# A change to a kernel

A Trainium2 kernel in Tile. Each change is traced through the code before it is run; then its result is given, and at the end why.

## The inputs

From the reference program:

~~~python
D_MODEL = 1024
BATCH = 1
SEQ = 512
DEPTH = 2
DEC_BATCH = 1
DEC_SEQ = 512
PAST_LEN = 128
RET_WIDTH = D_MODEL // 2
RET_HEADS = 4
RET_HEAD_DIM = RET_WIDTH // RET_HEADS
HY_WIDTH = D_MODEL // 4
POOL_WIDTH = D_MODEL // 4
POOL_GROUPS = 4
POOL_GROUP_DIM = POOL_WIDTH // POOL_GROUPS
POOL_WINDOWS = (2, 4, 8, 16)
IN_WIDTH = 4 * RET_WIDTH + 3 * HY_WIDTH + POOL_WIDTH
CHUNK = 128
ROPE_THETA = 10000.0
HY_ORDER = 2
HY_EMB_BANDS = 16
HY_EMB_DIM = 1 + 2 * HY_EMB_BANDS
HY_FILTER_HIDDEN = 64
HY_MIN_DECAY = math.log(1e-2) / 1.5
HY_MAX_DECAY = math.log(1e-2) / 0.3
D_FF = 2816
PLE_DIM = 256
EPS = 1e-6
kernel_name = "hybrid_retention_hyena_pool_encoder"
~~~

The reference program's inputs, by name, type and shape:

~~~text
x_prompt: float32 [1, 512, 1024]
x_sample: float32 [1, 512, 1024]
p_prompt: float32 [2, 1, 512, 256]
p_sample: float32 [2, 1, 512, 256]
norm_mix: float32 [2, 1024]
w_in: float32 [2, 1024, 3072]
ret_decay_fwd: float32 [2, 4]
ret_decay_bwd: float32 [2, 4]
ret_gn: float32 [2, 512]
hy_short_conv: float32 [2, 3, 768]
hy_w1: float32 [2, 33, 64]
hy_b1: float32 [2, 64]
hy_freq: float32 [2, 64]
hy_w2: float32 [2, 64, 64]
hy_b2: float32 [2, 64]
hy_w3: float32 [2, 64, 1024]
hy_bias: float32 [2, 2, 256]
pool_w: float32 [2, 4, 64, 64]
pool_scale: float32 [2, 256]
w_out: float32 [2, 1024, 1024]
norm_ffn: float32 [2, 1024]
ffn_w_up: float32 [2, 1024, 5632]
ffn_conv: float32 [2, 3, 2816]
ffn_w_down: float32 [2, 2816, 1024]
ple_w: float32 [2, 256, 1024]
ple_gate_w: float32 [2, 1024, 1024]
ple_norm: float32 [2, 1024]
norm_final: float32 [1024]
~~~

## The kernel

This version passes the check below. Parts that the changes do not touch are left out, as marked.

~~~python
from contextlib import ExitStack
import numpy as np
import concourse.bass as bass
import concourse.tile as tile
from concourse import mybir
from concourse._compat import with_exitstack
F32 = mybir.dt.float32
F16 = mybir.dt.float16
ACTF = mybir.ActivationFunctionType
ALU = mybir.AluOpType
PSUM = bass.MemoryType.PSUM
DRAM = bass.MemoryType.DRAM
T = 512
DM = 1024
NB = DM // 128
DEPTH = 2
HEADS = 4
DFF = 2816
NPAIR = DFF // 128
PARTS = [(0, 6), (6, 12), (12, 17), (17, 22)]
HYW = 256
EPS = 1e-6
WS = 64.0
QS = 8.0
PS = 8.0
VS = 4.0
MIXS = 16.0
FFS = 8.0
RS = 64.0
LAG = 5
PLAIN = 3
EARLY = "pl1"
LAT = {
    "cs": (0.9, 8.0),
    "h": (0.0, 8.0),
    "hb": (0.0, 13.0),
    "pool": (0.0, 11.0),
    "fold": (0.0, 6.0),
    "tok": (0.9, 4.0),
    "spec": (0, 10.0),
    "inv": (0, 8.0),
    "qk": (0.0, 5.0),
    "pt": (2.6, 8.0),
    "ov": (2.6, 3.0),
    "mixr": (0.0, 3.5),
    "x": (0, 3.0),
    "act": (0, 2.5),
    "xs": (0.0, 1.0),
    "e": (0.0, 3.0),
    "xf": (0.0, 4.0),
    "tot": (9.0, 9.0),
    "rec": (12.0, 20.0),
    "sin": (8.0, 11.0),
}
AHEAD = 21.0
WBUFS = 9
V_NMIX, V_NFFN, V_PLE, V_GN, V_HYC, V_FC, V_PSC, V_LGF, V_LGB, V_END = 0, 8, 16, 24, 28, 46, 112, 114, 118, 122
def tile_order():
    names = ["v00", "v01", "v10", "v11"]
    for h, more in enumerate((["hy0", "hy1", "hy2", "hy3"], ["hy4", "hy5", "pl0"], ["pl1"], [])):
        names += [f"q{h}", f"k{h}", f"g{h}"] + more
    names += [f"o{m}" for m in range(NB)]
    for j in range(PLAIN):
        names += [f"fg{j}", f"fu{j}"]
    tiles, steps = list(names), list(names)
    for j in range(PLAIN, NPAIR):
        tiles += [f"fg{j}", f"fu{j}"]
        seven = [f"f{j}.{q}" for q in range(7)]
        if j == PLAIN:
            steps += seven
        else:
            last = steps.pop(cut)
            steps[cut:cut] = [seven[0], last, seven[1], seven[2]]
            steps += seven[3:]
        cut = len(steps) - 1
        for t, (a, b) in enumerate(PARTS):
            if j == b - 1:
                ds = [f"d{t}_{m}" for m in range(NB)]
                tiles += ds
                steps += ds
    more = ["p0", "p1"] + [f"s{m}" for m in range(NB)]
    return tiles + more, steps + more
def step_time(name):
    if "." in name:
        return 2.58
    if name[0] == "d":
        a, b = PARTS[int(name[1])]
        return 1.29 * (b - a)
    return 10.3
TILES, STEPS = tile_order()
TILE_AT = {n: i for i, n in enumerate(TILES)}
STEP_AT = {n: i for i, n in enumerate(STEPS)}
NT, NS = len(TILES), len(STEPS)
class Trunk:
    def __init__(self, ctx, tc, io, dbg=None, depth=DEPTH):
        self.tc, self.nc, self.io, self.dbg, self.depth = tc, tc.nc, io, dbg or {}, depth
        pool = lambda name, bufs, **k: ctx.enter_context(tc.tile_pool(name=name, bufs=bufs, **k))
        self.cp = pool("const", 1)
        self.wr = pool("wraw", 4)
        self.wp = pool("wsplit", WBUFS)
        self.gp = pool("gen", 64)
        self.pp = pool("pad", 4)
        self.dp = pool("decay", 2)
        self.sp = pool("stat", 12)
        self.ps = pool("psum", 8, space=PSUM)
        self.dr = pool("dram", 1, space=DRAM)
        self.wt = {}
        self.plan_weights()
    def g(self, shape=(128, T), dt=F32, name="g"):
        return self.gp.tile(list(shape), dt, tag="g", name=name)
    def bank(self, shape=(128, T), dt=F32, name="ps"):
        return self.ps.tile(list(shape), dt, tag="ps", name=name)
    def act(self, out, in_, func=ACTF.Copy, **k):
        return self.nc.scalar.activation(out=out, in_=in_, func=func, **k)
    def stt(self, out, in0, scalar, in1, op0=ALU.mult, op1=ALU.add):
        return self.nc.vector.scalar_tensor_tensor(out=out, in0=in0, scalar=scalar, in1=in1, op0=op0, op1=op1)
    def tt(self, out, in0, in1, op, eng=None):
        return (eng or self.nc.vector).tensor_tensor(out=out, in0=in0, in1=in1, op=op)
    def ts(self, out, in0, s1, s2=None, op0=ALU.mult, op1=None, eng=None):
        k = {} if op1 is None else {"op1": op1}
        return (eng or self.nc.vector).tensor_scalar(out=out, in0=in0, scalar1=s1, scalar2=s2, op0=op0, **k)
    def load(self, out, in_):
        self.nc.sync.dma_start(out=out, in_=in_)
    def store(self, out, in_):
        self.nc.scalar.dma_start(out=out, in_=in_)
    def split(self, hi, lo, src, scale=1.0):
        self.act(hi, src, scale=scale)
        if isinstance(scale, float) and scale == 1.0:
            self.tt(lo, src, hi, ALU.subtract)
        else:
            self.stt(lo, src, scale, hi, ALU.mult, ALU.subtract)
    def dump(self, name, ap):
        if name in self.dbg:
            self.nc.sync.dma_start(out=self.dbg[name], in_=ap)
    def plan_weights(self):
        self.pieces, self.need, self.at = [], [], []
        clock, wants = 0.0, []
        for i in range(self.depth * NS):
            l, name = divmod(i, NS)
            name = STEPS[name]
            j, _, q = name.partition(".")
            if not q:
                self.pieces.append((self.piece_tile, l, name))
                wants.append(self.pieces[-1])
            else:
                if q == "0":
                    at = len(self.pieces) - (5 if self.pieces[-1][0] == self.piece_pair else 0)
                    self.pieces.insert(at, (self.piece_load, l, j))
                    self.pieces += [(self.piece_pair, l, j, k) for k in range(7)]
                wants.append((self.piece_pair, l, j, (0, 2, 3, 4, 5, 6, 6)[int(q)]))
            self.at.append(clock)
            clock += step_time(name)
        where = {p[1:]: k for k, p in enumerate(self.pieces)}
        for w in wants:
            self.need.append(max(self.need[-1:] + [where[w[1:]] + 1]))
        self.wnext = 0
        self.live = []
    def room(self):
        here = min(self.pos)
        self.live = [u for u in self.live if u >= here]
        return len(self.live) < WBUFS
    def prep(self, i):
        while self.wnext < self.need[i]:
            assert self.room()
            self.piece()
        k = i
        while k + 1 < len(self.at):
            frm = min(self.pos) if "." in STEPS[(k + 1) % NS] else i
            if self.at[k + 1] > self.at[frm] + AHEAD:
                break
            k += 1
        while self.wnext < self.need[k] and self.room():
            self.piece()
    def piece(self):
        p = self.pieces[self.wnext]
        p[0](*p[1:])
        self.wnext += 1
    def wtile(self, l, last):
        self.live.append(l * NS + STEP_AT[last])
        return self.wp.tile([128, 2, 1024], F16, tag="wspl", name="wspl")
    def raw(self, l, name):
        n = 1024
        if name[0] == "d":
            a, b = PARTS[int(name[1])]
            n = (b - a) * 128
        raw = self.wr.tile([128, 1024], F32, tag="wraw", name="wraw")
        self.load(raw[:, :n], self.io["w"][l * NT + TILE_AT[name]][:, :n])
        return raw, n
    def piece_tile(self, l, name):
        raw, n = self.raw(l, name)
        spl = self.wtile(l, name)
        self.split(spl[:, 0, :n], spl[:, 1, :n], raw[:, :n], WS)
        self.wt[l, name] = spl
    def piece_load(self, l, j):
        self.wt[l, j] = [self.raw(l, "fg" + j[1:])[0], self.raw(l, "fu" + j[1:])[0]]
    def piece_pair(self, l, j, k):
        g, u = self.wt[l, j]
        a11, a12, a21, a22 = g[:, 0:512], g[:, 512:1024], u[:, 0:512], u[:, 512:1024]
        if k in (0, 1, 3, 5):
            self.wt[l, j, k] = self.wtile(l, f"{j}.{(1, 6, 3, 5)[(0, 1, 3, 5).index(k)]}")
        t, half, q, src = ((0, 0, 0, a11), (1, 0, 6, a22), (0, 1, 1, a22), (3, 0, 2, a12), (3, 1, 3, a11),
                           (5, 0, 4, a12), (5, 1, 5, a21))[k]
        gq = self.nc.gpsimd
        if k == 2:
            self.tt(a22, a21, a22, ALU.add, gq)
            self.tt(a21, a11, a21, ALU.subtract, gq)
        elif k == 4:
            self.tt(a11, a22, a11, ALU.subtract, gq)
        elif k == 5:
            self.tt(a12, a12, a11, ALU.subtract, gq)
        w = self.wt[l, j, t][:, :, half * 512:half * 512 + 512]
        self.split(w[:, 0], w[:, 1], src, WS)
        self.wt[l, f"{j}.{q}"] = w
    def weight(self, l, name, *ss):
        i = l * NS + STEP_AT[name]
        for s in ss:
            self.pos[s] = i
        self.prep(i)
        return self.wt[l, name]
    def mm3(self, out, w, xs, n=8, order=None):
        order = list(order or range(n))
        wv = w[:, :, 0:n * 128].rearrange("p l (k f) -> p l k f", k=n)
        for i, kb in enumerate(order):
            first, last = i == 0, i == len(order) - 1
            x = xs[kb]
            self.nc.tensor.matmul(out, wv[:, 0, kb, :], x[:, 0], start=first, stop=False)
            self.nc.tensor.matmul(out, wv[:, 0, kb, :], x[:, 1], start=False, stop=False)
            self.nc.tensor.matmul(out, wv[:, 1, kb, :], x[:, 0], start=False, stop=last)
    def pass3(self, out, lh, ll, rh, rl, first, last):
        self.nc.tensor.matmul(out, lh, rh, start=first, stop=False)
        self.nc.tensor.matmul(out, lh, rl, start=False, stop=False)
        self.nc.tensor.matmul(out, ll, rh, start=False, stop=last)
    def rsqrt(self, src, n, scale):
        st = lambda nm: self.sp.tile([128, 16], F32, tag="st", name=nm)[:, :n]
        t, y = st("t"), st("y")
        self.ts(t, src, scale, EPS, ALU.mult, ALU.add)
        self.tt(y, t, self.mhalf[:, :n], ALU.pow, self.nc.gpsimd)
        return y
    def sumsq(self, acc, x, scale=1.0, eng=None):
        sq = self.g(name="sq")
        self.act(sq, x, ACTF.Square, scale=scale)
        if acc is None:
            return sq
        new = self.g(name="acc")
        self.tt(new, acc, sq, ALU.add, eng)
        return new
    def load_first(self):
        nc, cp, io = self.nc, self.cp, self.io
        self.ident = cp.tile([128, 128], F32, name="ident")
        self.ident16 = cp.tile([128, 128], F16, name="ident16")
        self.ones = cp.tile([128, 128], F32, name="ones")
        nc.vector.memset(self.ones, 1.0)
        self.ones16 = cp.tile([128, 128], F16, name="ones16")
        nc.vector.memset(self.ones16, 1.0 / RS)
        self.mhalf = cp.tile([128, 4], F32, name="mhalf")
        nc.vector.memset(self.mhalf, -0.5)
        self.load(self.ident, io["ident"])
        nc.vector.tensor_copy(self.ident16, self.ident)
        self.rope = cp.tile([128, 2, T], F32, name="rope")
    def consts(self):
        nc, cp, io = self.nc, self.cp, self.io
        self.vec, self.fcw, self.hcw, self.pscale, self.gns = [], [], [], [], []
        for l in range(self.depth):
            v = cp.tile([128, V_END], F32, name=f"vec{l}")
            self.load(v, io["vec"][l])
            f = cp.tile([128, 108], F32, name=f"scaled{l}")
            self.ts(f[:, 0:18], v[:, V_HYC:V_HYC + 18], 1.0 / WS)
            self.ts(f[:, 18:84], v[:, V_FC:V_FC + 66], 1.0 / WS)
            self.ts(f[:, 84:86], v[:, V_PSC:V_PSC + 2], MIXS)
            self.ts(f[:, 86:90], v[:, V_GN:V_GN + 4], MIXS / (PS * VS))
            self.vec.append(v)
            self.hcw.append(f[:, 0:18])
            self.fcw.append(f[:, 18:84])
            self.pscale.append(f[:, 84:86])
            self.gns.append(f[:, 86:90])
        self.nfin = cp.tile([128, NB], F32, name="nfin")
        self.load(self.nfin, io["nfin"])
        self.ddec = self.dr.tile([self.depth, HEADS, 128, 896], F32, name="ddec")
        self.ksp = self.dr.tile([9, 128, T], F32, name="ksp")
        self.xsp = self.dr.tile([2, NB, 128, T], F32, name="xsp")
    def log_sigmoid(self, out, x, n):
        st = lambda nm: self.sp.tile([128, 16], F32, tag="st", name=nm)[:, :n]
        ax, y, s, z, p = st("ax"), st("yy"), st("ss"), st("zz"), st("pp")
        self.ts(ax, x, -1.0)
        self.tt(ax, ax, x, ALU.min)
        self.act(y, ax, ACTF.Exp)
        self.ts(z, y, 2.0, None, ALU.add)
        self.nc.vector.reciprocal(out=z, in_=z)
        self.tt(s, y, z, ALU.mult)
        self.tt(z, s, s, ALU.mult)
        nc_ = [2.0 / (2 * k + 1) for k in range(9)]
        self.ts(p, z, nc_[8], nc_[7], ALU.mult, ALU.add)
        for k in range(6, -1, -1):
            self.tt(p, p, z, ALU.mult)
            self.ts(p, p, nc_[k], None, ALU.add)
        self.tt(p, p, s, ALU.mult)
        self.ts(ax, x, 0.0, None, ALU.min)
        self.tt(out, ax, p, ALU.subtract)
    def decay_thread(self, l, ev):
        nc, io = self.nc, self.io
        dpm = [[self.g(name="dpm")[:, 0:448] for _ in range(2)] for _ in range(2)]
        for c in range(2):
            for k in range(2):
                self.load(dpm[c][k], io["dpm"][:, k, c * 448:(c + 1) * 448])
        lg = self.cp.tile([128, 8], F32, name=f"lg{l}")
        self.log_sigmoid(lg, self.vec[l][:, V_LGF:V_LGF + 8], 8)
        yield 0.0, 4.0
        for h in range(HEADS):
# ... lines 309 to 315 left out
    def sine(self, a):
# ... lines 317 to 326 left out
        lim = 3.1415925
        self.ts(a, a, lim, -lim, ALU.min, ALU.max)
        self.act(a, a, ACTF.Sin)
    def filter_thread(self, l, ev):
        nc, io = self.nc, self.io
        ft = self.g(name="feats")
        self.load(ft[0:33, :], io["feats"])
        fw = self.g(name="fw")
        self.load(fw[0:64, 0:132], io["fw"][l])
        w3 = []
        for o in range(2):
            w = self.g(name="w3")
            self.load(w[0:64, :], io["w3"][l][:, o * T:(o + 1) * T])
            w3.append(w)
        bias = self.g(name="bias")
        self.load(bias, io["hbias"][l])
        w1, w2, b1, fr, b2 = fw[0:33, 0:64], fw[0:64, 64:128], fw[0:64, 128:129], fw[0:64, 129:130], fw[0:64, 130:131]
        yield 0.0, 0.0
        a = self.g(name="fa")
        p = self.bank(name="fp")
        nc.tensor.matmul(p[0:64, :], w1, ft[0:33, :], start=True, stop=True)
        self.ts(a[0:64, :], p[0:64, :], b1, fr, ALU.add, ALU.mult)
        self.sine(a[0:64, :])
        yield 0.9, LAT["sin"][l > 0]
        a2 = self.g(name="fa2")
        p = self.bank(name="fp")
        nc.tensor.matmul(p[0:64, :], w2, a[0:64, :], start=True, stop=True)
        self.ts(a2[0:64, :], p[0:64, :], b2, fr, ALU.add, ALU.mult)
        self.sine(a2[0:64, :])
        yield 0.9, LAT["sin"][l > 0]
        S = [self.g([128, 2, HYW], name=f"fs{j}") for j in range(4)]
        D = [self.g([128, 2, HYW], name=f"fd{j}") for j in range(4)]
        tot = self.g([128, 2, HYW], name="ftot")
        decs = []
        for j in range(2):
            dec = self.g(name="fdec")
            self.load(dec, io["fdecay"][:, 2 * j:2 * j + 2])
            decs.append(dec)
        for j in range(4):
            decb = decs[j // 2][:, (j % 2) * HYW:(j % 2 + 1) * HYW].rearrange("p (o c) -> p o c", o=1).to_broadcast([128, 2, HYW])
            for o in range(2):
                p = self.bank(name="fp")
                nc.tensor.matmul(p, a2[0:64, j * 128:(j + 1) * 128], w3[o][0:64, :], start=True, stop=True)
                hf = self.g([128, 2, HYW], name="hfb")
                self.tt(hf, p.rearrange("p (d c) -> p d c", d=2), decb, ALU.mult)
# ... lines 372 to 375 left out
                if j == 0:
                    self.tt(tot[:, o], ab[:, 0], ab[:, 1], ALU.add)
                else:
                    self.tt(tot[:, o], tot[:, o], ab[:, 0], ALU.add)
                    self.tt(tot[:, o], tot[:, o], ab[:, 1], ALU.add)
                self.tt(S[j][:, o], hf[:, 0], hf[:, 1], ALU.add)
                self.tt(D[j][:, o], hf[:, 0], hf[:, 1], ALU.subtract)
                yield 0.9, (3.0 if (j, o) != (3, 1) else LAT["tot"][l > 0])
        p = self.bank(name="fp")
        nc.tensor.matmul(p, self.ones, tot.rearrange("p o c -> p (o c)"), start=True, stop=True)
        rec = self.g(name="frec")
        nc.vector.reciprocal(out=rec, in_=p)
# ... lines 388 to 390 left out
        for k in range(2):
            for dst, X, op in ((sa, S, ALU.add), (sb, S, ALU.subtract), (da, D, ALU.add), (db, D, ALU.subtract)):
                t = self.g(name="fold")
                self.tt(t, fl(X[k]), fl(X[k + 2]), op, nc.gpsimd if k else None)
                dst.append(t)
        sa1 = self.g(name="fold1")
# ... lines 397 to 405 left out
        for i, (kind, pr, src) in enumerate(use):
            while len(mats) < min(i + 3, len(use)):
                m = self.g([128, 2, 128], name="fmat")
                self.load(m, io["fdft"][len(mats)])
# ... lines 410 to 429 left out
    def conv3(self, p, w, j, n):
        c = self.g(name="conv")
        self.act(c, p, ACTF.Copy, scale=w[:, n + j:n + j + 1])
        self.stt(c[:, 1:T], p[:, 0:T - 1], w[:, j:j + 1], c[:, 1:T])
        self.stt(c[:, 0:T - 1], p[:, 1:T], w[:, 2 * n + j:2 * n + j + 1], c[:, 0:T - 1])
        return c
    def fold(self, c):
        ab = self.g([128, 2, 256], name="ab")
        self.tt(ab[:, 0], c[:, 0:256], c[:, 511:255:-1], ALU.add)
        self.tt(ab[:, 1], c[:, 0:256], c[:, 511:255:-1], ALU.subtract)
        s = self.g([128, 2, 2, 256], F16, name="abs")
        self.split(s[:, 0], s[:, 1], ab)
        return s
# ... lines 443 to 515 left out
    def pooling(self, p, b, rc):
        nc = self.nc
        gq = nc.gpsimd
        pad = lambda nm: self.pp.tile([128, 528], F32, tag="pad", name=nm)
# ... lines 520 to 538 left out
    def rotate(self, p):
        sw = self.g(name="sw")
        self.act(sw[0:64, :], p[64:128, :])
        self.act(sw[64:128, :], p[0:64, :])
        t = self.g(name="rt")
        self.tt(t, p, self.rope[:, 0], ALU.mult)
        self.tt(sw, sw, self.rope[:, 1], ALU.mult, self.nc.gpsimd)
        self.tt(t, t, sw, ALU.add, self.nc.gpsimd)
        r = self.g([128, 2, T], F16, name="qk")
        self.split(r[:, 0], r[:, 1], t)
        return r
    def values(self, l, hf, h, s, tp, out):
# ... lines 551 to 559 left out
        mu = self.sp.tile([128, 16], F32, tag="st", name="mu")[:, 0:4]
# ... lines 561 to 567 left out
    def norm_steps(self, acc, scale, out):
# ... lines 569 to 573 left out
        rh = self.sp.tile([128, 16], F16, tag="st", name="rh")[:, 0:4]
        rl = self.sp.tile([128, 16], F32, tag="st", name="rl")[:, 0:4]
# ... lines 576 to 602 left out
    def pool_thread(self, l, b, m, u, pw, mix, ev):
        yield LAT["pool"]
        q = self.bank(name="pq")
        self.nc.tensor.matmul(q, pw, m, start=True, stop=True)
        out = self.g([128, 2, T], F16, name="mixp")
        self.split(out[:, 0], out[:, 1], q, self.pscale[l][:, b:b + 1])
        mix[6 + b] = out
        yield 0.86, 2.0
        ev.set()
    def hyena_thread(self, l, hy, evs, mix, ev):
# ... lines 613 to 640 left out
        ev.set()
    def head_thread(self, l, hd, qk, v, sg, dec, mix, ev):
        yield LAT["qk"]
        pt = []
# ... lines 645 to 673 left out
    def main_thread(self, s):
        nc, io = self.nc, self.io
# ... lines 676 to 687 left out
        for l in range(self.depth):
# ... lines 689 to 692 left out
            hw = self.hcw[l]
            mix = [None] * NB
            done = []
            hy, hev = [], [Event() for _ in range(6)]
            v = []
            for name in TILES[:TILE_AT["o0"]]:
                if name[0] == "v":
                    if name[2] == "0":
                        v.append([])
                        for tp in range(2):
                            self.values(l, int(name[1]), h, s, tp, v[-1])
                            yield 5.2, 0.0
                    continue
                if name == EARLY and s == 0 and l + 1 < self.depth:
                    self.spawn(self.filter_thread(l + 1, self.khat_ev[l + 1]))
                p = self._proj(l, name, h, s)
                if name[:2] == "hy":
                    if name == "hy0" and s == 0:
                        self.load_dft(l)
                    j = int(name[2])
                    hy.append(self.conv3(p, hw, j, 6))
                    yield 5.15, 0.0
# ... lines 715 to 718 left out
                elif name[:2] == "pl":
                    b = int(name[2])
                    if b == 0:
                        pw = self.g(name="poolw")
                        self.load(pw[:, 0:256], io["poolw"][l])
                    rc = self.g(name="rc")
                    self.load(rc, io["rcnt"][b])
                    m = self.pooling(p, b, rc)
                    yield 5.15, 0.0
# ... lines 728 to 735 left out
                else:
                    hd = int(name[1])
                    sg = self.g(name="sg")
                    self.act(sg, p, ACTF.Sigmoid, scale=1.0 / WS)
                    self.stt(sg, p, 1.0 / WS, sg, ALU.mult, ALU.mult)
                    dec = self.dp.tile([128, 896], F32, tag="dec", name="dec")
                    nc.sync.dma_start(out=dec, in_=self.ddec[l, hd])
                    yield 5.15, 0.0
                    done.append(Event())
                    self.spawn(self.head_thread(l, hd, qk, v, sg, dec, mix, done[-1]))
            h = None
            yield done
            src = io["x"] if l == 0 else self.xsp
            x = []
            acc = None
            for m in range(NB):
                t = self.g(name="x")
                self.load(t, src[s, m])
                p = self._proj(l, f"o{m}", mix, s)
                self.stt(t, p, 1.0 / (WS * MIXS), t)
                acc = self.sumsq(acc, t)
                x.append(t)
                me.urgent = m == 7
                yield 5.15, (0.0 if m < 7 else LAT["x"][1])
            mix = None
            h = []
            f = self.ffn[l]
            yield from self.h_steps(s, x, acc, vec[:, V_NFFN:V_NFFN + NB], h, f.hn[s])
            f.h[s], f.x[s] = h, x
            if s == 1:
                self.ffn_sums(f)
            for j in range(PLAIN):
                c = self.conv3(self._proj(l, f"fg{j}", h, s), self.fcw[l], j, NPAIR)
                self.act(c, c, ACTF.Gelu_apprx_tanh)
                yield 5.15, 0.0
                self.gated(f, s, c, self._proj(l, f"fu{j}", h, s))
                c = None
                yield 5.15, 0.0
            h = None
            if s == 0:
                yield [f.done]
            else:
                yield from self.ffn_joint(l, f)
                f.done.set(self.clock)
                yield 0.0, 0.0
            acts, t = f.acts[s], len(PARTS) - 1
            f.acts[s] = None
            pe = []
            for k in range(2):
                pin = self.g(name="pin")
                self.load(pin, io["p"][l, s, k])
                q = self.g([128, 2, T], F16, name="psp")
                self.split(q[:, 0], q[:, 1], pin)
                pe.append(q)
            for m in range(NB):
                self.down(l, t, m, s, acts, x)
                yield 0.645 * len(acts), 0.0
            acts = None
            xs = []
            for m in range(NB):
                t = self.g([128, 2, T], F16, name="xs")
                self.split(t[:, 0], t[:, 1], x[m])
# ... lines 798 to 800 left out
            acc = None
            for m in range(NB):
                w = self.weight(l, f"p{m // 4}", s)[:, :, (m % 4) * 256:(m % 4 + 1) * 256]
                p = self.bank(name="pe")
                self.mm3(p, w, pe, n=2)
                t = self.g(name="e")
                self.act(t, p, scale=1.0 / WS)
                acc = self.sumsq(acc, t)
                e.append(t)
                yield 1.3, 0.0
            ev = Event()
            self.spawn(self.ple_thread(e, acc, vec, ev))
            acc, late = None, []
            for m in range(NB):
                p = self._proj(l, f"s{m}", xs, s)
                sg = self.g(name="sg")
                self.act(sg, p, ACTF.Sigmoid, scale=1.0 / WS)
                late.append((m, sg))
                yield 5.15, 0.0
                if m == 0:
                    continue
                if m == 1:
                    yield [ev]
                for i, sg in late:
                    self.tt(sg, sg, e[i], ALU.mult, nc.gpsimd)
                    self.tt(x[i], x[i], sg, ALU.add)
                    acc = self.sumsq(acc, x[i])
                    if l + 1 < self.depth:
                        self.store(out=self.xsp[s, i], in_=x[i])
                late = []
            e = xs = None
            me.urgent = True
            yield LAT["xf"]
        out = []
        yield from self.norm_steps(acc, 1.0 / DM, out)
        for m in range(NB):
            t = self.g(name="out")
            self.stt(t, x[m], self.nfin[:, m:m + 1], out[0], ALU.mult, ALU.mult)
            nc.sync.dma_start(out=io["y"][s, m], in_=t)
    def gated(self, f, s, c, up):
        self.stt(c, up, FFS / WS, c, ALU.mult, ALU.mult)
        at = self.g([128, 2, T], F16, name="at")
        self.split(at[:, 0], at[:, 1], c)
        f.acts[s].append(at)
    def ffn_sums(self, f):
        (a, b), gq = f.hn, self.nc.gpsimd
        f.sums = [[], [], [], []]
        def part(i, t):
            o = self.g([128, 2, T], F16, name="hs")
            self.split(o[:, 0], o[:, 1], t)
            f.sums[i].append(o)
        for k in range(4):
            self.tt(a[k], b[k], a[k], ALU.subtract, gq if k % 2 else None)
            part(0, a[k])
        for k in range(4):
# ... lines 856 to 864 left out
    def down(self, l, t, m, s, acts, x):
        p = self._proj(l, f"d{t}_{m}", acts, s, n=len(acts))
        self.stt(x[m], p, 1.0 / (WS * FFS), x[m])
    def ffn_joint(self, l, f):
        nc, fcw = self.nc, self.fcw[l]
        b11, b21, b22 = f.h[0][0:4], f.h[0][4:8], f.h[1][4:8]
        t1, t2, t3, t4 = f.sums
# ... lines 872 to 874 left out
        first = STEP_AT[f"f{PLAIN}.0"]
        end = STEP_AT[f"d{len(PARTS) - 1}_0"]
        for name in STEPS[first:end]:
            if name[0] == "d":
                t, m = int(name[1]), int(name[3:])
                for s in range(2):
                    if m == 0:
                        f.down[s], f.acts[s] = f.acts[s], f.acts[s][PARTS[t][1] - PARTS[t][0]:]
                    self.weight(l, name, 0, 1)
                    self.down(l, t, m, s, f.down[s][:PARTS[t][1] - PARTS[t][0]], f.x[s])
                    if m == NB - 1:
                        f.down[s] = None
                yield 1.29 * (PARTS[t][1] - PARTS[t][0]), 0.0
                continue
            j, q = name[1:].split(".")
            j, q = int(j), int(q)
            w = self.weight(l, name, 0, 1)
            st = state.setdefault(j, {})
# ... lines 893 to 902 left out
            elif q == 2:
                self.tt(st["r1"], p, st["r1"], ALU.add)
                st["c0"] = self.conv3(st.pop("r1"), fcw, j, NPAIR)
                self.act(st["c0"], st["c0"], ACTF.Gelu_apprx_tanh)
                del st["Z"]
            elif q == 3:
                st["r2"] = self.g(name="r2")
                self.act(st["r2"], p)
            elif q == 4:
                self.tt(st["r2"], p, st["r2"], ALU.add)
                st["c1"] = self.conv3(st.pop("r2"), fcw, j, NPAIR)
                self.act(st["c1"], st["c1"], ACTF.Gelu_apprx_tanh)
                del st["Y"]
            elif q == 5:
                self.tt(st["r5"], p, st["r5"], ALU.add)
                self.gated(f, 1, st.pop("c1"), st.pop("r5"))
            else:
                self.gated(f, 0, st.pop("c0"), p)
                del state[j]
            st = p = None
            yield 2.58, 0.0
    def product(self, out, w, xs, first):
        for kb in range(4):
            wh, wl = (w[:, i, kb * 128:(kb + 1) * 128] for i in range(2))
            mm = lambda a, b, start=False, stop=False: self.nc.tensor.matmul(
                out, a, b, start=start, stop=stop, skip_group_check=not first)
            mm(wh, xs[kb][:, 0], start=first and kb == 0)
            mm(wh, xs[kb][:, 1])
            mm(wl, xs[kb][:, 0], stop=kb == 3)
    def ple_thread(self, e, acc, vec, ev):
        yield LAT["e"]
        out = []
        yield from self.norm_steps(acc, 1.0 / DM, out)
        for m in range(NB):
            self.stt(e[m], e[m], vec[:, V_PLE + m:V_PLE + m + 1], out[0], ALU.mult, ALU.mult)
        yield 0.0, 1.0
        ev.set()
    def spawn(self, gen):
        t = Thread(gen, len(self.threads))
        t.ready = self.clock
        self.threads.append(t)
        return t
    def schedule(self, mains):
        for t in mains:
            t.main = True
        while True:
            live = [t for t in self.threads if not t.over]
            if not live:
                return
            able = []
            for t in live:
                if t.wait is not None:
                    if any(e.time is None for e in t.wait):
                        continue
                    t.ready = max([t.ready] + [e.time for e in t.wait])
                    t.wait = None
                lag = LAG + 2 if STEPS[self.pos[0] % NS][0] == "f" else LAG
                if t is mains[0] and not mains[1].over and self.pos[0] - self.pos[1] >= lag:
                    continue
                able.append(t)
            now = [t for t in able if t.ready <= self.clock + 0.05]
            if not now:
                first = min(t.ready for t in able)
                now = [t for t in able if t.ready <= first + 0.05]
            now.sort(key=lambda t: (t.main and not t.urgent, t.at))
            t = now[0]
            self.clock = max(self.clock, t.ready)
            t.step(self)
    def _proj(self, l, nm, h, s, n=8):
        p = self.bank(name=nm)
        self.mm3(p, self.weight(l, nm, s), h, n=n)
        return p
    def run(self):
        self.threads = []
        self.clock = 0.0
        self.pos = [0, 0]
        self.khat_ev = [Event() for _ in range(self.depth)]
        self.ffn = [Ffn() for _ in range(self.depth)]
        a = self.spawn(self.main_thread(0))
        b = self.spawn(self.main_thread(1))
        self.load_first()
        a.step(self)
        a.step(self)
        self.consts()
        f = self.spawn(self.filter_thread(0, self.khat_ev[0]))
        f.step(self)
        f.ready = 18.0
        self.prep(0)
        b.step(self)
        b.ready = 24.0
        b.urgent = True
        self.load(self.rope, self.io["rope"])
        self.clock = 0.0
        for l in range(self.depth):
            self.spawn(self.decay_thread(l, None)).ready = 45.0 + 400.0 * l
        self.schedule([a, b])
class Ffn:
    def __init__(self):
        self.h, self.x, self.hn, self.sums = [None, None], [None, None], [[], []], None
        self.acts, self.down, self.done = [[], []], [None, None], Event()
class Event:
    def __init__(self):
        self.time = None
        self.owner = None
    def set(self, time=None):
        self.time = Thread.now if time is None else time
class Thread:
    now = 0.0
    def __init__(self, gen, at):
        self.gen, self.at, self.ready, self.wait, self.over, self.main = gen, at, 0.0, None, False, False
        self.urgent = False
    def step(self, k):
        Thread.now = max(self.ready, k.clock)
        try:
            r = next(self.gen)
        except StopIteration:
            self.over = True
            return
        if isinstance(r, list):
            self.wait = list(r)
        else:
            k.clock += r[0]
            self.ready = k.clock + r[1]
@with_exitstack
def trunk_kernel(ctx: ExitStack, tc: tile.TileContext, io, dbg=None, depth=DEPTH):
    k = Trunk(ctx, tc, io, dbg, depth)
    with tc.manual_schedule(engines={mybir.EngineType.PE, mybir.EngineType.SP}):
        k.run()
def _parts(a):
    hi = a.astype(np.float16)
    lo = (a - hi.astype(np.float64)).astype(np.float16)
    return hi, lo
def tables():
# ... lines 1036 to 1068 left out
    for par in range(2):
        for cs in range(2):
            f = np.concatenate(freq[par * 2:par * 2 + 2]).astype(np.float64)
            wgt = np.ones(256)
            if par == 0:
                wgt[0] = 0.5
                if cs == 1:
                    f[0] = 512.0
            fun = np.sin if cs else np.cos
            m = fun(2 * np.pi * f[None, :] * tau[:, None] / 1024)
            fm.append(np.stack(_parts(m), 0).reshape(2, 2, 128, 256).transpose(2, 1, 0, 3))
# ... lines 1080 to 1085 left out
    for kind, pr in (("r", 0), ("r", 1), ("n", 0), ("r", 2), ("r", 3), ("i", 0), ("i", 1), ("i", 2), ("i", 3)):
# ... lines 1087 to 1089 left out
        a = 2 * np.pi * ((f[None, :] * j) % 1024) / 1024
        m = np.sin(a) if kind == "i" else np.cos(a)
        if kind == "i" and pr >= 2:
            m[0] = np.sin(np.pi * (f % 4) / 2)
        mats.append(m.reshape(2, 128, 128).transpose(1, 0, 2))
    out["fdft"] = np.ascontiguousarray(np.stack(mats)).astype(f4)
    return out
def pack(inp, depth=DEPTH):
    a = {k: np.asarray(v) for k, v in inp.items()}
    f4 = np.float32
    out = tables()
    x = np.stack([a["x_prompt"][0], a["x_sample"][0]])
    out["x"] = np.ascontiguousarray(x.transpose(0, 2, 1).reshape(2, NB, 128, T))
    p = np.stack([a["p_prompt"][:, 0], a["p_sample"][:, 0]], 1)
    out["p"] = np.ascontiguousarray(p.transpose(0, 1, 3, 2).reshape(DEPTH, 2, 2, 128, T))
    w = np.zeros((depth, NT, 128, 1024), f4)
    def put(l, name, m):
        k = m.shape[0] // 128
        v = m.reshape(k, 128, m.shape[1]).transpose(1, 0, 2).reshape(128, -1)
        w[l, TILE_AT[name], :, :v.shape[1]] = v
    for l in range(depth):
        wi = a["w_in"][l]
        for j in range(6):
            put(l, f"hy{j}", wi[:, 2048 + j * 128:2176 + j * 128])
        for j in range(2):
# ... lines 1115 to 1117 left out
            for m in range(4):
                w[l, TILE_AT[f"p{j}"], :, m * 256:(m + 1) * 256] = (
                    a["ple_w"][l][:, (j * 4 + m) * 128:(j * 4 + m + 1) * 128].reshape(2, 128, 128).transpose(1, 0, 2).reshape(128, 256))
        for h in range(HEADS):
            put(l, f"q{h}", wi[:, h * 128:(h + 1) * 128])
            put(l, f"k{h}", wi[:, 512 + h * 128:640 + h * 128])
            put(l, f"g{h}", wi[:, 1536 + h * 128:1664 + h * 128])
        for m in range(NB):
            c = slice(m * 128, (m + 1) * 128)
            put(l, f"o{m}", a["w_out"][l][:, c])
            put(l, f"s{m}", a["ple_gate_w"][l][:, c])
            for t, (k0, k1) in enumerate(PARTS):
                put(l, f"d{t}_{m}", a["ffn_w_down"][l][k0 * 128:k1 * 128, c])
        for j in range(NPAIR):
            put(l, f"fg{j}", a["ffn_w_up"][l][:, j * 128:(j + 1) * 128])
            put(l, f"fu{j}", a["ffn_w_up"][l][:, DFF + j * 128:DFF + (j + 1) * 128])
    out["w"] = w.reshape(depth * NT, 128, 1024)
    col = lambda v: v.reshape(-1, 128).T
    vec = np.zeros((depth, 128, V_END), f4)
    fw = np.zeros((depth, 64, 132), f4)
    pw = np.zeros((depth, 128, 256), f4)
    for l in range(depth):
        vec[l, :, V_NMIX:V_NMIX + 8] = col(a["norm_mix"][l])
        vec[l, :, V_NFFN:V_NFFN + 8] = col(a["norm_ffn"][l])
        vec[l, :, V_PLE:V_PLE + 8] = col(a["ple_norm"][l])
        vec[l, :, V_GN:V_GN + 4] = col(a["ret_gn"][l])
        vec[l, :, V_HYC:V_HYC + 18] = col(a["hy_short_conv"][l])
        vec[l, :, V_FC:V_FC + 66] = col(a["ffn_conv"][l])
        vec[l, :, V_PSC:V_PSC + 2] = col(a["pool_scale"][l])
        vec[l, :, V_LGF:V_LGF + 4] = a["ret_decay_fwd"][l][None]
        vec[l, :, V_LGB:V_LGB + 4] = a["ret_decay_bwd"][l][None]
        fw[l, 0:33, 0:64] = a["hy_w1"][l]
        fw[l, :, 64:128] = a["hy_w2"][l]
        for k, n in enumerate(("hy_b1", "hy_freq", "hy_b2")):
            fw[l, :, 128 + k] = a[n][l]
        for g in range(4):
            c = (g // 2) * 128 + (g % 2) * 64
            pw[l, (g % 2) * 64:(g % 2) * 64 + 64, c:c + 64] = a["pool_w"][l, g]
    out["vec"], out["fw"], out["poolw"] = vec, fw, pw
    out["w3"] = np.ascontiguousarray(a["hy_w3"][:depth])
    out["hbias"] = np.ascontiguousarray(np.broadcast_to(a["hy_bias"][:depth].reshape(depth, 1, 512), (depth, 128, 512)))
    out["nfin"] = np.ascontiguousarray(col(a["norm_final"]))
    return out
def kernel(**inputs):
    import concourse.bacc as bacc
    from concourse.bass_utils import run_bass_kernel_spmd
    nc = bacc.Bacc("TRN2", target_bir_lowering=False, num_devices=1)
    arrays, io = {}, {}
    for name, v in pack(inputs).items():
        arrays[f"in_{name}"] = v
        io[name] = nc.dram_tensor(f"in_{name}", v.shape, mybir.dt.from_np(v.dtype), kind="ExternalInput").ap()
    io["y"] = nc.dram_tensor("out_y", (2, NB, 128, T), F32, kind="ExternalOutput").ap()
    with tile.TileContext(nc) as tc:
        trunk_kernel(tc, io)
    r = run_bass_kernel_spmd(nc, [arrays], core_ids=[0])
    y = r.results[0]["out_y"].reshape(2, DM, T).transpose(0, 2, 1)
    return np.ascontiguousarray(y[0:1]), np.ascontiguousarray(y[1:2])
~~~

## The check

Each version is built for the chip and then run in the instruction-level simulator with its race detector on. The run must end, and the outputs must be finite and agree with the reference within bounds. A version can fail by a data race, a semaphore race, a deadlock, NaN or inf, wrong values, a read of memory that it has not written, or a refusal by the build. The simulator fills memory that was never written with NaN and refuses most reads of bytes that still belong to an earlier tile. Tile gives a tile its slot at its first write; tiles of one tag take their slots in the order in which the code first writes them, while other ready work may be reordered; a deadlock over slots is found when the kernel is built.

## Change 1, to the kernel above

~~~diff
--- before.py
+++ after.py
@@ -54,6 +54,7 @@
 }
 AHEAD = 21.0
 WBUFS = 9
+RBUFS = 4
 V_NMIX, V_NFFN, V_PLE, V_GN, V_HYC, V_FC, V_PSC, V_LGF, V_LGB, V_END = 0, 8, 16, 24, 28, 46, 112, 114, 118, 122
 def tile_order():
     names = ["v00", "v01", "v10", "v11"]
@@ -96,7 +97,7 @@
         self.tc, self.nc, self.io, self.dbg, self.depth = tc, tc.nc, io, dbg or {}, depth
         pool = lambda name, bufs, **k: ctx.enter_context(tc.tile_pool(name=name, bufs=bufs, **k))
         self.cp = pool("const", 1)
-        self.wr = pool("wraw", 4)
+        self.wr = pool("wraw", RBUFS)
         self.wp = pool("wsplit", WBUFS)
         self.gp = pool("gen", 64)
         self.pp = pool("pad", 4)
@@ -133,19 +134,19 @@
         if name in self.dbg:
             self.nc.sync.dma_start(out=self.dbg[name], in_=ap)
     def plan_weights(self):
-        self.pieces, self.need, self.at = [], [], []
+        self.raws, self.pieces, self.need, self.at = [], [], [], []
         clock, wants = 0.0, []
         for i in range(self.depth * NS):
             l, name = divmod(i, NS)
             name = STEPS[name]
             j, _, q = name.partition(".")
             if not q:
+                self.raws.append((l, name))
                 self.pieces.append((self.piece_tile, l, name))
                 wants.append(self.pieces[-1])
             else:
                 if q == "0":
-                    at = len(self.pieces) - (5 if self.pieces[-1][0] == self.piece_pair else 0)
-                    self.pieces.insert(at, (self.piece_load, l, j))
+                    self.raws += [(l, "fg" + j[1:]), (l, "fu" + j[1:])]
                     self.pieces += [(self.piece_pair, l, j, k) for k in range(7)]
                 wants.append((self.piece_pair, l, j, (0, 2, 3, 4, 5, 6, 6)[int(q)]))
             self.at.append(clock)
@@ -153,8 +154,8 @@
         where = {p[1:]: k for k, p in enumerate(self.pieces)}
         for w in wants:
             self.need.append(max(self.need[-1:] + [where[w[1:]] + 1]))
-        self.wnext = 0
-        self.live = []
+        self.wnext = self.lnext = self.freed = 0
+        self.live, self.rawt = [], {}
     def room(self):
         here = min(self.pos)
         self.live = [u for u in self.live if u >= here]
@@ -175,26 +176,32 @@
         p = self.pieces[self.wnext]
         p[0](*p[1:])
         self.wnext += 1
+        self.load_raws()
     def wtile(self, l, last):
         self.live.append(l * NS + STEP_AT[last])
         return self.wp.tile([128, 2, 1024], F16, tag="wspl", name="wspl")
-    def raw(self, l, name):
-        n = 1024
-        if name[0] == "d":
-            a, b = PARTS[int(name[1])]
-            n = (b - a) * 128
-        raw = self.wr.tile([128, 1024], F32, tag="wraw", name="wraw")
-        self.load(raw[:, :n], self.io["w"][l * NT + TILE_AT[name]][:, :n])
-        return raw, n
+    def width(self, name):
+        if name[0] != "d":
+            return 1024
+        a, b = PARTS[int(name[1])]
+        return (b - a) * 128
+    def load_raws(self, ahead=RBUFS):
+        while self.lnext < min(self.freed + ahead, len(self.raws)):
+            l, name = self.raws[self.lnext]
+            n = self.width(name)
+            raw = self.wr.tile([128, 1024], F32, tag="wraw", name="wraw")
+            self.load(raw[:, :n], self.io["w"][l * NT + TILE_AT[name]][:, :n])
+            self.rawt[l, name] = raw
+            self.lnext += 1
     def piece_tile(self, l, name):
-        raw, n = self.raw(l, name)
+        n = self.width(name)
+        raw = self.rawt.pop((l, name))
         spl = self.wtile(l, name)
         self.split(spl[:, 0, :n], spl[:, 1, :n], raw[:, :n], WS)
         self.wt[l, name] = spl
-    def piece_load(self, l, j):
-        self.wt[l, j] = [self.raw(l, "fg" + j[1:])[0], self.raw(l, "fu" + j[1:])[0]]
+        self.freed += 1
     def piece_pair(self, l, j, k):
-        g, u = self.wt[l, j]
+        g, u = (self.rawt[l, n + j[1:]] for n in ("fg", "fu"))
         a11, a12, a21, a22 = g[:, 0:512], g[:, 512:1024], u[:, 0:512], u[:, 512:1024]
         if k in (0, 1, 3, 5):
             self.wt[l, j, k] = self.wtile(l, f"{j}.{(1, 6, 3, 5)[(0, 1, 3, 5).index(k)]}")
@@ -211,6 +218,9 @@
         w = self.wt[l, j, t][:, :, half * 512:half * 512 + 512]
         self.split(w[:, 0], w[:, 1], src, WS)
         self.wt[l, f"{j}.{q}"] = w
+        if k == 6:
+            self.freed += 2
+            del self.rawt[l, "fg" + j[1:]], self.rawt[l, "fu" + j[1:]]
     def weight(self, l, name, *ss):
         i = l * NS + STEP_AT[name]
         for s in ss:
@@ -256,19 +266,21 @@
         nc.vector.memset(self.mhalf, -0.5)
         self.load(self.ident, io["ident"])
         nc.vector.tensor_copy(self.ident16, self.ident)
+        self.vec = [cp.tile([128, V_END], F32, name=f"vec{l}") for l in range(self.depth)]
+        self.load(self.vec[0], io["vec"][0])
         self.rope = cp.tile([128, 2, T], F32, name="rope")
     def consts(self):
         nc, cp, io = self.nc, self.cp, self.io
-        self.vec, self.fcw, self.hcw, self.pscale, self.gns = [], [], [], [], []
+        self.fcw, self.hcw, self.pscale, self.gns = [], [], [], []
+        for l in range(1, self.depth):
+            self.load(self.vec[l], io["vec"][l])
         for l in range(self.depth):
-            v = cp.tile([128, V_END], F32, name=f"vec{l}")
-            self.load(v, io["vec"][l])
+            v = self.vec[l]
             f = cp.tile([128, 108], F32, name=f"scaled{l}")
             self.ts(f[:, 0:18], v[:, V_HYC:V_HYC + 18], 1.0 / WS)
             self.ts(f[:, 18:84], v[:, V_FC:V_FC + 66], 1.0 / WS)
             self.ts(f[:, 84:86], v[:, V_PSC:V_PSC + 2], MIXS)
             self.ts(f[:, 86:90], v[:, V_GN:V_GN + 4], MIXS / (PS * VS))
-            self.vec.append(v)
             self.hcw.append(f[:, 0:18])
             self.fcw.append(f[:, 18:84])
             self.pscale.append(f[:, 84:86])
@@ -822,7 +834,7 @@
                 if m == 1:
                     yield [ev]
                 for i, sg in late:
-                    self.tt(sg, sg, e[i], ALU.mult, nc.gpsimd)
+                    self.tt(sg, sg, e[i], ALU.mult, nc.gpsimd if i < NB - 1 else None)
                     self.tt(x[i], x[i], sg, ALU.add)
                     acc = self.sumsq(acc, x[i])
                     if l + 1 < self.depth:
@@ -983,12 +995,15 @@
         self.load_first()
         a.step(self)
         a.step(self)
-        self.consts()
+        self.load_raws(2)
         f = self.spawn(self.filter_thread(0, self.khat_ev[0]))
         f.step(self)
         f.ready = 18.0
-        self.prep(0)
+        self.load_raws()
         b.step(self)
+        self.consts()
+        for _ in range(2):
+            self.piece()
         b.ready = 24.0
         b.urgent = True
         self.load(self.rope, self.io["rope"])
@@ -1167,7 +1182,7 @@
         arrays[f"in_{name}"] = v
         io[name] = nc.dram_tensor(f"in_{name}", v.shape, mybir.dt.from_np(v.dtype), kind="ExternalInput").ap()
     io["y"] = nc.dram_tensor("out_y", (2, NB, 128, T), F32, kind="ExternalOutput").ap()
-    with tile.TileContext(nc) as tc:
+    with tile.TileContext(nc, schedule_with_timeline_sim=True) as tc:
         trunk_kernel(tc, io)
     r = run_bass_kernel_spmd(nc, [arrays], core_ids=[0])
     y = r.results[0]["out_y"].reshape(2, DM, T).transpose(0, 2, 1)
~~~

### Trace

1. The hunks, in order.
- `RBUFS = 4`, and `pool("wraw", RBUFS)`: the same four slots.
- `plan_weights`: a list `raws` is added, and the `piece_load` pieces and their insertion five places back are gone. New counters are `lnext` and `freed`, and `rawt` is a new dict.
- `piece` calls `load_raws` after each piece.
- `raw` becomes `width` plus `load_raws`. `piece_tile` pops from `rawt` and adds one to `freed`. `piece_pair` reads `rawt`, and at `k == 6` adds two and deletes both entries.
- `load_first` makes both `vec` tiles and loads `vec[0]`. `consts` loads the rest.
- The gate product at `i == 7` moves from GpSimd to VectorE.
- `run`: `load_raws(2)`, the filter step, `load_raws()`, b's step, `consts`, then two pieces in place of `prep(0)`.
- `TileContext(nc, schedule_with_timeline_sim=True)`.

2. Is `raws` in the order in which the pieces consume it? Plain steps append one raw and one piece together. At `q == "0"` two raws and seven pair pieces are appended together. The awkward place is a pair next to the down tiles. For j=5 (PARTS end 6), `cut` points at `f5.6`, and then d0_0..d0_7 are appended. For j=6 the pop and insert give `f6.0, f5.6, f6.1, f6.2, d0_0..d0_7, f6.3..f6.6`. The raws become fg6, fu6, d0_0..d0_7, and the pieces become seven pair pieces of f6, then eight tiles. All seven f6 pieces come before d0_0, so `freed` rises in raw order. The orders agree.

3. Is each raw loaded before its piece reads it? The invariant after a piece is `lnext = min(freed + 4, len(raws))`.
- Start: `load_raws(2)` gives lnext=2 (v00, v01). `load_raws()` gives 4 (v10, v11). Piece 0 pops v00, freed=1, and raw 4 is loaded. Piece 1 pops v01, freed=2, and raw 5 is loaded.
- Middle: let fg6 be raw r. Before pair k=0, freed=r and lnext=r+4, so fg6 and fu6 are both present. Through k=0..5 freed stays r and nothing is loaded. At k=6 freed=r+2 and two loads follow.
- Last: the second layer's s7 is the last raw. `len(self.raws)` caps the loop, and the last pop finds its key.
No KeyError arises. The names are `n + j[1:]` with j="f6", so "fg6" and "fu6", as stored.

4. Can the fifth raw tile meet a slot that is never released? Raw n+4 is written only once `freed` is at least n+1, so every read of raw n is already in the code. For a pair the sources are a11, a22, the new a22, a12, the new a11, the new a12 and the new a21, the last at k=6. `freed += 2` stands after that k=6 `self.split(...)`. The in-place GpSimd writes at k=2, 4 and 5 are accesses of the same tile too, and come before the release. `del self.rawt[...]` removes only the Python entry. Nothing reads `g` or `u` afterwards, because the removed `self.wt[l, j]` list had `piece_pair` as its only printed reader.

5. Can the SP queue, whose order is fixed by `manual_schedule`, close a cycle? The load of raw n+4 needs one free slot of the four, so it waits at the latest for the ACT and DVE splits of piece n, plus GpSimd for a pair. Those wait for raw n, earlier on SP, and for a `wspl` slot. That slot is held by a weight whose step is below `min(self.pos)`. For the weights fetched in `_proj` and in `ffn_joint`, its matmuls are already in the code, since `weight` returns and the matmuls follow before the next step moves `pos`. Their inputs come from loads earlier still. Every edge points backwards in code order, and first writes within a tag keep code order, so the earliest unfinished instruction can always proceed. Later activation or `x` loads may stall behind a raw load, but that costs only time.

6. Does `assert self.room()` still hold? Only `wtile` adds to `live`, and `piece_load` never did. `need` comes from `where`, which is now shorter by the load pieces. The tile and pair pieces forced at each step are those forced before, because their relative order is unchanged. The old insertion at `len - 5` only placed a load among them. At the start, `prep(0)` would have made pieces while at[k] stays at or below 21.0. The times are 0, 10.3, 20.6 and 30.9, so three pieces; now there are two. The first `weight` call has need[0]=1 and then fetches the third as lookahead. `live` is 3 against 9, with pos [0, 0]. No assertion is reached.

7. `where` is keyed by `p[1:]`, either (l, name) or (l, j, k). The wanted entries use the same forms, and no wanted key was a `piece_load`.

8. Is any constant read before it is written under its name? `self.vec[0]` is loaded in `load_first`. `vec[1]` is loaded in `consts` before the `self.ts` calls read it. a's two steps ran before `consts` in the passing order, when `self.vec` did not exist, so they need neither it nor `hcw`. b now runs its first step before `consts`. It runs the same `main_thread` code, and the first steps of a stopped short of any such attribute, though lines 676 to 687 are left out and could depend on `s`. The filter thread's first step is printed: it loads `ft`, `fw`, `w3` and `bias` and touches neither `vec` nor `ksp`. The decay threads, which read `self.vec[l]` and write `ddec`, start in `schedule`, after `consts`.

9. Do the two `vec` tiles share one slot in a pool with `bufs=1`? They carry the names vec0 and vec1 as before, where both also had to live together from one variable `v`. Their shapes match and space does not grow. The tags are by name or the passing version would already have collided, so the comprehension changes nothing.

10. Does `g` usage shift? The emission order of `g` users was a, a, filter, b, and it still is. `consts` and the pieces take no `g` tile. `piece` does not touch `self.clock`, so the thread interleaving is kept.

11. The gate product with `i == 7`: `sg` and `e[7]` are full SBUF tiles of 128 partitions and fp32, and the output is `sg`. VectorE accepts this, and both inputs start at partition 0. The following VectorE op reads `sg`. The Trainium skill's VectorE page warns that the pipeline drain does not make a same-engine read after write safe. Here Tile tracks that dependency and emits the semaphore, since no critical section surrounds it.

12. `schedule_with_timeline_sim=True` changes how the free engines are ordered. The Trainium skill does not say more. Steps 4 and 5 do not rest on a particular order of ACT, DVE or GpSimd. That the keyword is accepted cannot be shown from the code.

13. Weighing: no fault was followed to a failure. The riskiest new access is the early load into a reused `wraw` slot, closed by `while self.lnext < min(self.freed + ahead, len(self.raws))` together with `freed += 2` only at `k == 6`. The remaining doubts are the unseen first step of b and the builder option. The forecast is that the version passes.

Verdict before the run: it passes the check (chance of passing: 88 in 100).

### Result

The version passed the check.

## Why change 1 passed

A near version read memory that it had not written, or went out of bounds:

~~~text
RuntimeError: Attempt to read data for sbuf tensor vec1_94 (id: 12) accessed memory that's uninitialized
~~~

From that version to this one:

~~~diff
--- before.py
+++ after.py
@@ -273,4 +273,6 @@
         nc, cp, io = self.nc, self.cp, self.io
         self.fcw, self.hcw, self.pscale, self.gns = [], [], [], []
+        for l in range(1, self.depth):
+            self.load(self.vec[l], io["vec"][l])
         for l in range(self.depth):
             v = self.vec[l]
@@ -284,6 +286,4 @@
             self.pscale.append(f[:, 84:86])
             self.gns.append(f[:, 86:90])
-        for l in range(1, self.depth):
-            self.load(self.vec[l], io["vec"][l])
         self.nfin = cp.tile([128, NB], F32, name="nfin")
         self.load(self.nfin, io["nfin"])
@@ -1183,5 +1183,5 @@
         io[name] = nc.dram_tensor(f"in_{name}", v.shape, mybir.dt.from_np(v.dtype), kind="ExternalInput").ap()
     io["y"] = nc.dram_tensor("out_y", (2, NB, 128, T), F32, kind="ExternalOutput").ap()
-    with tile.TileContext(nc) as tc:
+    with tile.TileContext(nc, schedule_with_timeline_sim=True) as tc:
         trunk_kernel(tc, io)
     r = run_bass_kernel_spmd(nc, [arrays], core_ids=[0])
~~~

The place that could break most easily is the split of the `vec` loads. Before the change, each trip of the loop in `consts` loaded `v` and then scaled it. Now the tiles are made in `load_first`, which loads only `self.vec[0]`. In `consts`, `f` is computed from `v = self.vec[l]` by four `self.ts` calls for l = 0 and l = 1. What keeps this right is `for l in range(1, self.depth): self.load(self.vec[l], io["vec"][l])`, which stands before that loop.

The near version had those two lines after the loop. Its `self.ts` calls at l = 1 then read a tile that nothing had written, and the message names it: `vec1_94`, "accessed memory that's uninitialized". The message does not name the reading instruction; it is likely the first scaling, of `v[:, V_HYC:V_HYC + 18]`. Tile orders a read after a write that the code has already issued, so a later load cannot serve an earlier read. That rule follows from the code order and the message. The near version also lacked `schedule_with_timeline_sim=True`, but that option loads no bytes.

The raw tiles hold for another reason. `load_raws` stops at `self.freed + ahead`, and a pair adds two to `freed` only at `k == 6`, after its last read.

On a chip. No chip run of this version is shown, and a pass in the simulator leaves that open.

The trace in hindsight. The forecast was right. Step 8 decided it: `vec[1]` is loaded in `consts` before the `self.ts` calls read it. Step 13 ranks the `wraw` reuse as the riskiest access, while the near version broke at the load of step 8. Recounted: `lnext` goes 2, 4, 5, 6 at the start; the pieces of f6 precede d0_0; three starts (0, 10.3, 20.6) lie within 21.0. Step 8 rested on left-out lines for b's first step, step 6 for the first `weight` call, and step 9 partly on the passing kernel for the separate slots. The pass settles those doubts for the check, and also that the builder accepts the keyword of step 12.

To carry over. When a change separates the making of a tile from its load, or splits one loop's loads between two functions, list for every index the load and the first read in code order. Index 0 being loaded early says nothing about index 1.
